# A change to a kernel

A Trainium2 kernel in Tile. Each change is traced through the code before it is run; then its result is given, and at the end why.

## The inputs

From the reference program:

~~~python
D_MODEL = 1024
BATCH = 1
SEQ = 512
DEPTH = 2
EXPAND = 2
D_INNER = EXPAND * D_MODEL
D_POOL = D_INNER // 2
D_SB = D_INNER - D_POOL
POOL_WINDOWS = (2, 4, 8, 16)
N_POOL_GROUPS = len(POOL_WINDOWS)
POOL_GROUP = D_POOL // N_POOL_GROUPS
SB_HEAD_DIM = 64
SB_HEADS = D_SB // SB_HEAD_DIM
SB_BLOCK = 128
CONV_WIDTH = 3
D_CONV = D_INNER
D_IN_EVEN = D_POOL + 3 * D_SB + D_INNER
D_IN_ODD = 3 * D_CONV + D_INNER
N_EVEN = (DEPTH + 1) // 2
N_ODD = DEPTH // 2
EPS = 1e-6
kernel_name = "hybrid_pool_stickbreak_shortconv_adaln"
_drawn_inputs = setup_inputs
def setup_inputs(seed: int = 0) -> dict:
    key = jax.random.key(seed)
    ks = jax.random.split(key, 16)
    f32 = jnp.float32
    D = D_MODEL
    nrm = lambda k, shp, sc: jax.random.normal(k, shp, f32) * sc
    return {
        "x": nrm(ks[0], (BATCH, SEQ, D), 1.0),
        "c": nrm(ks[1], (BATCH, D), 1.0),
        "norm_g": 1.0 + nrm(ks[2], (DEPTH, D), 0.02),
        "ada_w": nrm(ks[3], (DEPTH, D, 3 * D), 0.1 * D ** -0.5),
        "ada_b": nrm(ks[4], (DEPTH, 3 * D), 0.01),
        "even_w_in": nrm(ks[5], (N_EVEN, D, D_IN_EVEN), D ** -0.5),
        "pool_w": nrm(ks[6], (N_EVEN, N_POOL_GROUPS, POOL_GROUP, POOL_GROUP), POOL_GROUP ** -0.5),
        "pool_scale": 1.0 + nrm(ks[7], (N_EVEN, D_POOL), 0.02),
        "even_w_out": nrm(ks[8], (N_EVEN, D_INNER, D), D_INNER ** -0.5),
        "odd_w_in": nrm(ks[9], (N_ODD, D, D_IN_ODD), D ** -0.5),
        "conv_w": nrm(ks[10], (N_ODD, CONV_WIDTH, D_CONV), CONV_WIDTH ** -0.5),
        "conv_b": nrm(ks[11], (N_ODD, D_CONV), 0.01),
        "odd_w_out": nrm(ks[12], (N_ODD, D_INNER, D), D_INNER ** -0.5),
        "final_g": 1.0 + nrm(ks[13], (D,), 0.02),
    }
def setup_inputs(seed=0):
    import zlib
    import numpy as np
    out = dict(_drawn_inputs(seed))
    spreads = {}
    factors = {'ada_b': 2.971, 'pool_scale': 19.607, 'conv_b': 25.831, 'final_g': 7.533}
    for name, (base, spread) in spreads.items():
        noise = np.random.default_rng([zlib.crc32(name.encode()), seed]).standard_normal(out[name].shape)
        drawn = base * np.exp(spread * noise) if base else spread * noise
        out[name] = __import__('jax').numpy.asarray(drawn.astype(out[name].dtype))
    for name, factor in factors.items():
        out[name] = (out[name] * factor).astype(out[name].dtype)
    return out
~~~

## The kernel

This version passes the check below. Lines that stand in the diff are not repeated here, as marked.

~~~python
from contextlib import ExitStack
import concourse.bass as bass
import concourse.tile as tile
from concourse import mybir
from concourse.masks import make_identity
F32 = mybir.dt.float32
F32R = mybir.dt.float32r
AF = mybir.ActivationFunctionType
ALU = mybir.AluOpType
PSUM = bass.MemoryType.PSUM
PE = mybir.EngineType.PE
P = 128
S = 512
D = 1024
KT = D // P
EPS = 1e-6
WINDOWS = (2, 4, 8, 16)
PAD = 16
C_G = 0
C_B = 16
C_PS = 64
C_CW = 72
C_CB = 120
C_FG = 136
C_INV = 144
N_CST = 208
class Trunk:
    def __init__(self, ctx, tc, io):
        self.tc, self.nc, self.io = tc, tc.nc, io
        pool = lambda name, bufs, **kw: ctx.enter_context(tc.tile_pool(name=name, bufs=bufs, **kw))
        self.c1 = pool("c1", 1)
        self.wp = pool("wp", 2)
        self.yp = pool("yp", 9)
        self.ap = pool("ap", 1)
        self.tp = pool("tp", 2)
        self.pm = pool("pm", 3, space=PSUM)
        self.pz = pool("pz", 5, space=PSUM)
        self.units = []
        self.loaded = 0
        self.split_done = 0
# ... lines 41 to 83 stand in the diff
        if part == 1:
            nc.vector.scalar_tensor_tensor(
                col, col, 1.0, self.cst[:, C_G + layer * 8 + kt : C_G + layer * 8 + kt + 1], ALU.add, ALU.mult
# ... lines 87 to 119 stand in the diff
            self.hl[kt][:, sl], t[:, :n], m, self.hh[kt][:, sl].bitcast(F32), ALU.add, ALU.subtract
        )
    def mm3(self, ps, wh, wl, xh, xl, first, last):
        mm = self.nc.tensor.matmul
        mm(ps, wh, xh, start=first, stop=False)
        mm(ps, wh, xl, start=False, stop=False)
        mm(ps, wl, xh, start=False, stop=last)
    def mtile(self):
        wh, wl = self.next_unit()
        ps = self.pm.tile([P, S], F32, tag="m", name="m")
        for k in range(KT):
            c = slice(k * P, (k + 1) * P)
            self.mm3(ps, wh[:, c], wl[:, c], self.hh[k], self.hl[k], k == 0, k == KT - 1)
        return ps
    def ytile(self):
        return (
            self.yp.tile([P, S], F32R, tag="yh", name="yh"),
            self.yp.tile([P, S], F32R, tag="yl", name="yl"),
        )
    def silu_ps(self, ps, tag):
        sg = self.t512(tag)
# ... lines 141 to 157 stand in the diff
        ap = self.ap
        if which == "q":
            qe = ap.tile([P, S], F32R, tag="qe", name="qe")
            qo = ap.tile([P, S], F32R, tag="qo", name="qo")
            nc.scalar.copy(out=qe[lo_half], in_=ps[lo_half])
            nc.scalar.copy(out=qo[hi_half], in_=ps[hi_half])
            nc.vector.tensor_tensor(out=qe[hi_half], in0=ps[lo_half], in1=qe[lo_half].bitcast(F32), op=ALU.subtract)
            nc.vector.tensor_tensor(out=qo[lo_half], in0=ps[hi_half], in1=qo[hi_half].bitcast(F32), op=ALU.subtract)
            self.q = (qe, qo)
        else:
            ks = []
            for own, oth, s in ((lo_half, hi_half, "e"), (hi_half, lo_half, "o")):
                kh = ap.tile([P, S], F32R, tag="kh" + s, name="kh" + s)
                kl = ap.tile([P, S], F32R, tag="kl" + s, name="kl" + s)
                nc.scalar.copy(out=kh[own], in_=ps[own])
                nc.scalar.copy(out=kh[oth], in_=ps[own])
                nc.vector.tensor_tensor(out=kl[own], in0=ps[own], in1=kh[own].bitcast(F32), op=ALU.subtract)
                nc.vector.tensor_tensor(out=kl[oth], in0=ps[own], in1=kh[own].bitcast(F32), op=ALU.subtract)
                ks.append((kh, kl))
            self.k = ks
    ZOFF = {3: 0, 2: 512, 0: 896, 1: 1024}
    TOFF = {0: 0, 1: 512, 3: 896, 2: 1024}
    def attn_z(self, par):
        nc = self.nc
        q = self.q[par]
        kh, kl = self.k[par]
        sw = self.ap.tile([P, 1280], F32, tag="s", name="s", bufs=2)
        fw = self.ap.tile([P, 1281], F32, tag="f", name="f", bufs=2)
        nc.gpsimd.memset(fw[:, 1280:1281], 1.0)
        for blocks in ((3,), (2, 0), (1,)):
            ps = self.pz.tile([P, S], F32, tag="z", name="z")
            o0 = self.ZOFF[blocks[0]]
            for i in blocks:
                n = (i + 1) * P
                o = self.ZOFF[i] - o0
                qs = q[:, i * P : (i + 1) * P]
                nc.tensor.matmul(ps[:, o : o + n], qs, kh[:, :n], start=True, stop=False)
                nc.tensor.matmul(ps[:, o : o + n], qs, kl[:, :n], start=False, stop=True)
            w = sum((i + 1) * P for i in blocks)
            nc.scalar.activation(fw[:, o0 : o0 + w], ps[:, :w], AF.Sigmoid, scale=-0.125)
            nc.scalar.activation(sw[:, o0 : o0 + w], ps[:, :w], AF.Sigmoid, scale=0.125)
            for i in blocks:
                n = (i + 1) * P
                o = self.ZOFF[i]
                d = slice(o + i * P, o + n)
                for t, fill in ((fw, 1.0), (sw, 0.0)):
                    nc.gpsimd.affine_select(
                        out=t[:, d], in_=t[:, d], pattern=[[-1, P]], compare_op=ALU.is_gt,
                        fill=fill, base=0, channel_multiplier=1,
                    )
                r = fw[:, o : o + n][:, ::-1]
                nc.vector.tensor_tensor_scan(r, r, r, 1.0, ALU.mult, ALU.bypass)
        nc.vector.tensor_tensor(out=sw, in0=sw, in1=fw[:, 1:1281], op=ALU.mult)
        return sw
    def attn_t(self, sw):
        nc = self.nc
        ah = self.ap.tile([P, 1280], F32R, tag="ah", name="ah")
        al = self.ap.tile([P, 1280], F32R, tag="al", name="al")
        for cols in ((0,), (1, 3), (2,)):
            ps = self.pz.tile([P, S], F32, tag="z", name="z")
            o0 = self.TOFF[cols[0]]
            for kb in cols:
                for i in range(kb, 4):
                    so = self.ZOFF[i] + kb * P
                    do = self.TOFF[kb] + (i - kb) * P - o0
                    nc.tensor.transpose(ps[:, do : do + P], sw[:, so : so + P], self.ident)
            w = sum((4 - kb) * P for kb in cols)
            self.hilo(ah[:, o0 : o0 + w], al[:, o0 : o0 + w], ps[:, :w])
        return ah, al
    def attn_av(self, head, a):
        vs = self.vs
        ps = self.pm.tile([P, S], F32, tag="m", name="av")
        c = (head % 8) * P
        for n, t in enumerate(a):
            for kb in range(4):
                o = self.TOFF[kb]
                w = (4 - kb) * P
                self.nc.tensor.matmul(
                    ps[:, kb * P :], vs[:, kb, c : c + P], t[:, o : o + w],
                    start=(n == 0 and kb == 0), stop=(n == 1 and kb == 3),
                )
        return ps
    def av_post(self, par, ps, yt):
        nc = self.nc
        own = slice(0, 64) if par == 0 else slice(64, 128)
        oth = slice(64, 128) if par == 0 else slice(0, 64)
        nc.scalar.copy(out=yt[own], in_=ps[oth])
        nc.vector.tensor_tensor(out=yt[own], in0=ps[own], in1=yt[own], op=ALU.add)
    def v_post(self, ps, tb):
        nc = self.nc
        d = self.vs[:, tb].rearrange("p (g c) -> p g c", c=256)
        sp = ps.rearrange("p (g c) -> p g c", c=128)
        nc.scalar.copy(out=d[:, :, 0:64], in_=sp[:, :, 0:64])
        nc.scalar.copy(out=d[:, :, 192:256], in_=sp[:, :, 64:128])
        nc.vector.tensor_tensor(
            out=d[:, :, 64:128], in0=sp[:, :, 0:64], in1=d[:, :, 0:64].bitcast(F32), op=ALU.subtract
        )
        nc.vector.tensor_tensor(
            out=d[:, :, 128:192], in0=sp[:, :, 64:128], in1=d[:, :, 192:256].bitcast(F32), op=ALU.subtract
        )
    def pool_u(self, ps, j):
        nc = self.nc
        w = WINDOWS[j // 2]
        N = S + PAD
        u = self.t512("u", N, 1)
        nc.gpsimd.memset(u[:, :PAD], 0.0)
        nc.scalar.copy(out=u[:, PAD:], in_=ps)
        s, sh, n = u, 1, 0
        while sh < w:
            nx = self.t512("u%d" % (n % 2), N, 1)
            lo = 2 * sh - 1
            nc.gpsimd.tensor_tensor(out=nx[:, lo:], in0=s[:, lo:], in1=s[:, lo - sh : N - sh], op=ALU.add)
            s, sh, n = nx, sh * 2, n + 1
        p = self.t512("t2")
        nc.vector.scalar_tensor_tensor(p, s[:, PAD:], 1.0 / w, u[:, PAD:], ALU.mult, ALU.subtract)
        inv = self.cst[:, C_INV : C_INV + w]
        nc.vector.tensor_tensor(out=s[:, PAD : PAD + w], in0=s[:, PAD : PAD + w], in1=inv, op=ALU.mult)
        nc.vector.tensor_tensor(out=p[:, :w], in0=s[:, PAD : PAD + w], in1=u[:, PAD : PAD + w], op=ALU.subtract)
        h, l = self.ytile()
        self.hilo(h, l, p)
        return h, l
# ... lines 279 to 287 stand in the diff
            t = self.t512("t")
            j = 2 * g + m
            nc.vector.scalar_tensor_tensor(
                t, ps, self.cst[:, C_PS + j : C_PS + j + 1], sgs[m], ALU.mult, ALU.mult
            )
            y = self.ytile()
# ... lines 294 to 373 stand in the diff
                self.mm3v(pv[tb], self.hh[k][:, c], self.hl[k][:, c], wh[:, :512], wl[:, :512], f, l)
            for i in range(3):
                c = slice(512 + i * P, 512 + (i + 1) * P)
                self.mm3(pq[i], wh[:, c], wl[:, c], self.hh[k], self.hl[k], f, l)
        self.qk_post(pq[0], "q")
        self.qk_post(pq[1], "k")
# ... lines 380 to 386 stand in the diff
            st["a"] = self.attn_t(st.pop(("s", p, par)))
        def av(p, par):
            if par == 0:
                st["yt"] = self.t512("yt", bufs=1)
            aps = self.attn_av(2 * p + par, st["a"])
            self.av_post(par, aps, st["yt"])
            if par == 1:
                t = self.t512("t")
                nc.vector.tensor_tensor(out=t, in0=st["yt"], in1=sga.pop(p), op=ALU.mult)
                ya[p] = self.ytile()
# ... lines 397 to 440 stand in the diff
                        wc = slice(kk * 512, (kk + 1) * 512)
                        for tb in range(4):
                            c = slice(tb * P, (tb + 1) * P)
                            self.mm3v(
                                pv[tb], self.hh[k][:, c], self.hl[k][:, c], wh[:, wc], wl[:, wc], k == 0, k == KT - 1
                            )
# ... lines 447 to 481 stand in the diff
            acc = self.t512("t2")
            wc = lambda i: self.cst[:, C_CW + i * 16 + j : C_CW + i * 16 + j + 1]
            nc.vector.tensor_scalar(
                acc, cu[:, PAD:], wc(2), self.cst[:, C_CB + j : C_CB + j + 1], ALU.mult, ALU.add
            )
# ... lines 487 to 515 stand in the diff
    col = lambda a, n: a.reshape(n, P).T
    mt = lambda w, n: w.reshape(KT, P, n, P).transpose(2, 1, 0, 3).reshape(n, P, KT * P)
    a = {}
    a["x"] = f("x")[0].T.reshape(KT, P, S)
    a["c"] = f("c")
    a["ada"] = f("ada_w").transpose(0, 2, 1).reshape(2, 24, P, D)
    w0 = f("even_w_in")[0]
    v = w0[:, 3072:4096]
    sel = np.concatenate([w0[:, :3072], w0[:, 4096:]], axis=1)
    a["w0m"] = mt(sel, 40)
    a["w0s"] = np.concatenate(
        [v[:, :512], w0[:, 1024:1152], w0[:, 2048:2176], w0[:, 5120:5248]], axis=1
    ).reshape(KT, P, 896)
# ... lines 529 to 535 stand in the diff
    a["w1o"] = wo(f("odd_w_out")[0]).reshape(8, P, 2, 1024).transpose(0, 2, 1, 3)
    inv = np.broadcast_to((1.0 / np.arange(1, 17)).astype(np.float32), (P, 16))
    pad = np.zeros((P, N_CST - C_INV - 16), np.float32)
    a["cst"] = np.concatenate(
        [
            col(f("norm_g"), 16), col(f("ada_b"), 48), col(f("pool_scale"), 8), col(f("conv_w"), 48),
            col(f("conv_b"), 16), col(f("final_g"), 8), inv, pad,
        ],
        axis=1,
    )
    return {k: np.ascontiguousarray(t) for k, t in a.items()}
def kernel(**inputs):
# ... lines 548 to 564 stand in the diff
~~~

## The check

Each version is built for the chip and then run in the instruction-level simulator with its race detector on. The run must end, and the outputs must be finite and agree with the reference within bounds. A version can fail by a data race, a semaphore race, a deadlock, NaN or inf, wrong values, a read of memory that it has not written, or a refusal by the build. The simulator fills memory that was never written with NaN and refuses most reads of bytes that still belong to an earlier tile. Tile gives a tile its slot at its first write; tiles of one tag take their slots in the order in which the code first writes them, while other ready work may be reordered; a deadlock over slots is found when the kernel is built.

## Change 1, to the kernel above

~~~diff
--- before.py
+++ after.py
@@ -41,43 +41,48 @@
         self.used = 0
     def t512(self, tag, n=S, bufs=2):
         return self.tp.tile([P, n], F32, tag=tag, name=tag, bufs=bufs)
-    def hilo(self, hi, lo, src, bias=None):
+    def hilo(self, hi, lo, src, eng=None):
         self.nc.scalar.copy(out=hi, in_=src)
-        self.nc.vector.tensor_tensor(out=lo, in0=src, in1=hi.bitcast(F32), op=ALU.subtract)
-    def add_unit(self, src, cols):
-        self.units.append([src, cols, None, None, None])
+        (eng or self.nc.vector).tensor_tensor(out=lo, in0=src, in1=hi.bitcast(F32), op=ALU.subtract)
+    def add_unit(self, src, cols=1024, lo_eng=None):
+        self.units.append(dict(src=src, cols=cols, lo_eng=lo_eng, dst=None))
         return len(self.units) - 1
     def load_upto(self, n):
         while self.loaded < min(n, len(self.units)):
             u = self.units[self.loaded]
-            raw = self.wp.tile([P, 1024], F32, tag="raw", name="raw", bufs=3)
-            self.nc.sync.dma_start(raw[:, : u[1]], u[0])
-            u[2] = raw
+            u["raw"] = self.wp.tile([P, 1024], F32, tag="raw", name="raw", bufs=3)
+            self.nc.sync.dma_start(u["raw"][:, : u["cols"]], u["src"])
             self.loaded += 1
     def split_upto(self, n):
         while self.split_done < min(n, len(self.units)):
             self.load_upto(self.split_done + 1)
             u = self.units[self.split_done]
-            hi = self.wp.tile([P, 1024], F32R, tag="whi", name="whi")
-            lo = self.wp.tile([P, 1024], F32R, tag="wlo", name="wlo")
-            c = u[1]
-            self.hilo(hi[:, :c], lo[:, :c], u[2][:, :c])
-            u[3], u[4] = hi, lo
+            c = u["cols"]
+            if u["dst"] is None:
+                hi = self.wp.tile([P, 1024], F32R, tag="whi", name="whi", bufs=3)
+                lo = self.wp.tile([P, 1024], F32R, tag="wlo", name="wlo", bufs=3)
+            else:
+                hi, lo = u["dst"]
+            with self.tc.high_priority(offset=200):
+                self.hilo(hi[:, :c], lo[:, :c], u["raw"][:, :c], u["lo_eng"])
+            u["w"] = (hi, lo)
             self.split_done += 1
-    def next_unit(self):
+    def next_unit(self, ahead=2):
         i = self.used
         self.split_upto(i + 1)
         self.load_upto(i + 3)
-        self.split_upto(i + 2)
+        self.split_upto(i + 1 + ahead)
+        self.load_upto(i + 4)
         self.used += 1
-        return self.units[i][3], self.units[i][4]
-    def ada_tile(self, layer, part, kt):
-        nc = self.nc
-        j = part * KT + kt
-        raw = self.wp.tile([P, 1024], F32, tag="raw", name="araw", bufs=3)
-        nc.sync.dma_start(raw, self.io["ada"][layer, j])
-        col = self.ada[:, layer * 24 + j : layer * 24 + j + 1]
-        b = C_B + layer * 24 + j
+        return self.units[i]["w"]
+    def ada_load(self, layer, part, kt):
+        raw = self.wp.tile([P, 1024], F32, tag="araw", name="araw", bufs=3)
+        self.nc.sync.dma_start(raw, self.io["ada"][layer, part * KT + kt])
+        return raw
+    def ada_dot(self, layer, part, kt, raw):
+        nc = self.nc
+        col = self.adacol(layer, part, kt)
+        b = C_B + layer * 24 + part * KT + kt
         nc.vector.tensor_tensor_reduce(
             raw, raw, self.cbc, 1.0, self.cst[:, b : b + 1], ALU.mult, ALU.add, col
         )
@@ -87,33 +92,41 @@
             )
         elif part == 2:
             nc.vector.tensor_scalar_add(col, col, 1.0)
+    def ada_next(self, n):
+        for _ in range(min(n, len(self.ada_rest))):
+            a = self.ada_rest.pop(0)
+            self.ada_dot(*a, self.ada_load(*a))
     def adacol(self, layer, part, kt):
         i = layer * 24 + part * KT + kt
         return self.ada[:, i : i + 1]
-    def sumsq(self, ps, kt, sl, first, last):
+    def square(self, kt, sl, out=None):
+        sq = self.t512("t") if out is None else out
         n = sl.stop - sl.start
-        sq = self.t512("t")
         self.nc.scalar.activation(sq[:, :n], self.x[kt][:, sl], AF.Square)
-        self.nc.tensor.matmul(ps[:, :n], self.ones, sq[:, :n], start=first, stop=last)
-    def rstd(self, ps, n):
-        nc = self.nc
-        v = self.t512("t")
-        nc.vector.tensor_scalar(v[:, :n], ps[:, :n], 1.0 / D, EPS, ALU.mult, ALU.add)
-        r = self.t512("t2")
-        nc.vector.reciprocal(r[:, :n], v[:, :n])
-        s = self.t512("rstd", bufs=1)
-        nc.scalar.activation(s[:, :n], r[:, :n], AF.Sqrt)
-        nc.vector.scalar_tensor_tensor(r[:, :n], s[:, :n], -0.5, s[:, :n], ALU.mult, ALU.mult)
-        nc.vector.tensor_tensor(out=r[:, :n], in0=r[:, :n], in1=v[:, :n], op=ALU.mult)
-        nc.vector.scalar_tensor_tensor(s[:, :n], r[:, :n], 1.5, s[:, :n], ALU.add, ALU.mult)
-        return s
+        return sq
+    def colsum(self, ps, t, first, last):
+        self.nc.tensor.matmul(ps, self.ones, t, start=first, stop=last)
+    def rstd(self, ps, sl):
+        nc = self.nc
+        n = sl.stop - sl.start
+        y = self.rs[:, sl]
+        nc.scalar.activation(y, ps, AF.Abs_reciprocal_sqrt, bias=self.eps, scale=1.0 / D)
+        v = self.t512("t")[:, :n]
+        nc.vector.tensor_scalar(v, ps, 1.0 / D, EPS, ALU.mult, ALU.add)
+        r = self.t512("t2")[:, :n]
+        nc.vector.scalar_tensor_tensor(r, y, -0.5, y, ALU.mult, ALU.mult)
+        nc.vector.tensor_tensor(out=r, in0=r, in1=v, op=ALU.mult)
+        nc.vector.scalar_tensor_tensor(y, r, 1.5, y, ALU.add, ALU.mult)
+        return y
+    def preload_rsqrt(self, after):
+        self.nc.scalar.activation(self.junk, after, AF.Abs_reciprocal_sqrt, bias=self.eps, scale=0.0)
     def make_h(self, layer, kt, rstd, sl):
         nc = self.nc
         n = sl.stop - sl.start
         t = self.t512("t")
         m = self.adacol(layer, 0, kt)
         nc.vector.scalar_tensor_tensor(
-            t[:, :n], self.x[kt][:, sl], self.adacol(layer, 1, kt), rstd[:, :n], ALU.mult, ALU.mult
+            t[:, :n], self.x[kt][:, sl], self.adacol(layer, 1, kt), rstd, ALU.mult, ALU.mult
         )
         nc.scalar.activation(self.hh[kt][:, sl], t[:, :n], AF.Identity, bias=m)
         nc.vector.scalar_tensor_tensor(
@@ -141,17 +154,82 @@
         self.nc.scalar.activation(sg, ps, AF.Sigmoid)
         self.nc.vector.tensor_tensor(out=sg, in0=sg, in1=ps, op=ALU.mult)
         return sg
-    def outproj(self, layer, ys, mts):
-        for mt in mts:
-            wh, wl = self.next_unit()
-            ps = self.pm.tile([P, S], F32, tag="m", name="m")
-            n = len(ys)
-            for k, (yh, yl) in enumerate(ys):
-                c = slice(k * P, (k + 1) * P)
-                self.mm3(ps, wh[:, c], wl[:, c], yh, yl, k == 0, k == n - 1)
-            self.nc.vector.scalar_tensor_tensor(
-                self.x[mt], ps, self.adacol(layer, 2, mt), self.x[mt], ALU.mult, ALU.add
-            )
+    def out_mm(self, ps, w, ys, ks, sl=slice(0, S), n=8):
+        wh, wl = w
+        for k in ks:
+            c = slice(k * P, (k + 1) * P)
+            yh, yl = ys[k]
+            self.mm3(ps[:, sl], wh[:, c], wl[:, c], yh[:, sl], yl[:, sl], k == 0, k == n - 1)
+    def x_add(self, layer, mt, ps, sl=slice(0, S)):
+        x = self.x[mt][:, sl]
+        self.nc.vector.scalar_tensor_tensor(x, ps[:, sl], self.adacol(layer, 2, mt), x, ALU.mult, ALU.add)
+    def mbank(self):
+        return self.pm.tile([P, S], F32, tag="m", name="m")
+    def zbank(self):
+        return self.pz.tile([P, S], F32, tag="z", name="zb")
+    def outproj(self, layer, ys, hook=None):
+        for mt in range(8):
+            w = self.next_unit()
+            ps = self.mbank()
+            self.out_mm(ps, w, ys, range(8))
+            self.x_add(layer, mt, ps)
+            if hook:
+                hook(mt)
+    def outproj_norm(self, layer, ys, late=None):
+        acc = []
+        full, ha, hb = slice(0, S), slice(0, 256), slice(256, S)
+        def post(mt, ps):
+            self.x_add(layer, mt, ps)
+            if mt == 0:
+                acc.append(self.square(mt, full, self.t512("yt", bufs=1)))
+            else:
+                sq = self.square(mt, full)
+                self.nc.vector.tensor_tensor(out=acc[0], in0=acc[0], in1=sq, op=ALU.add)
+        first = 0
+        if late:
+            w0, w1 = self.next_unit(), self.next_unit(1)
+            p0, p1 = self.mbank(), self.mbank()
+            self.out_mm(p0, w0, ys, range(7))
+            late(0)
+            self.out_mm(p1, w1, ys, range(7))
+            late(1)
+            self.out_mm(p0, w0, ys, (7,))
+            post(0, p0)
+            self.out_mm(p1, w1, ys, (7,))
+            post(1, p1)
+            first = 2
+        for mt in range(first, 6):
+            w = self.next_unit()
+            ps = self.mbank()
+            self.out_mm(ps, w, ys, range(8))
+            post(mt, ps)
+        w6, w7 = self.next_unit(), self.next_unit()
+        p6, p7 = self.mbank(), self.mbank()
+        self.out_mm(p6, w6, ys, range(8), ha)
+        self.x_add(layer, 6, p6, ha)
+        s6 = self.square(6, ha, self.t512("u0", S + PAD, 1))
+        self.out_mm(p7, w7, ys, range(8), ha)
+        self.x_add(layer, 7, p7, ha)
+        s7 = self.square(7, ha, self.t512("u1", S + PAD, 1))
+        sa = self.zbank()[:, :256]
+        self.out_mm(p6, w6, ys, range(5), hb)
+        self.colsum(sa, acc[0][:, ha], True, False)
+        self.colsum(sa, s6[:, :256], False, False)
+        self.colsum(sa, s7[:, :256], False, True)
+        self.out_mm(p6, w6, ys, range(5, 8), hb)
+        ra = self.rstd(sa, ha)
+        self.x_add(layer, 6, p6, hb)
+        s6b = self.square(6, hb, self.t512("u0", S + PAD, 1))
+        self.out_mm(p7, w7, ys, range(8), hb)
+        self.x_add(layer, 7, p7, hb)
+        s7b = self.square(7, hb, self.t512("u1", S + PAD, 1))
+        def second():
+            sb = self.zbank()[:, :256]
+            self.colsum(sb, acc[0][:, hb], True, False)
+            self.colsum(sb, s6b[:, :256], False, False)
+            self.colsum(sb, s7b[:, :256], False, True)
+            return self.rstd(sb, hb)
+        return ra, second
     def qk_post(self, ps, which):
         nc = self.nc
         lo_half, hi_half = slice(0, 64), slice(64, 128)
@@ -279,9 +357,9 @@
     def pool_group(self, g, ps_in, sgs):
         nc = self.nc
         ys = []
-        wh, wl = self.pw
+        wh, wl = self.next_unit()
         for m in range(2):
-            ps = self.pm.tile([P, S], F32, tag="m", name="m")
+            ps = self.mbank()
             for k in range(2):
                 c = slice(k * 256 + m * P, k * 256 + (m + 1) * P)
                 self.mm3(ps, wh[:, c], wl[:, c], ps_in[k][0], ps_in[k][1], k == 0, k == 1)
@@ -294,80 +372,98 @@
             self.hilo(y[0], y[1], t)
             ys.append(y)
         return ys
-    def load_pw(self, g):
-        raw = self.wp.tile([P, 1024], F32, tag="raw", name="praw", bufs=3)
-        self.nc.sync.dma_start(raw[:, :512], self.io["pw"][g])
-        h = self.tp.tile([P, 512], F32R, tag="pwh", name="pwh", bufs=1)
-        l = self.tp.tile([P, 512], F32R, tag="pwl", name="pwl", bufs=1)
-        self.hilo(h, l, raw[:, :512])
-        self.pw = (h, l)
     def run(self):
         nc, io, tc = self.nc, self.io, self.tc
         c1 = self.c1
-        self.cbc = c1.tile([P, D], F32, name="cbc")
-        nc.sync.dma_start(self.cbc, io["c"].broadcast_to([P, D]))
+        crow = self.wp.tile([P, 1024], F32, tag="araw", name="crow", bufs=3)[0:1]
+        nc.sync.dma_start(crow, io["c"])
         self.x = [c1.tile([P, S], F32, name="x%d" % k) for k in range(KT)]
         for k in range(KT):
             nc.sync.dma_start(self.x[k], io["x"][k])
-        self.cst = c1.tile([P, N_CST], F32, name="cst")
-        nc.sync.dma_start(self.cst, io["cst"])
         self.ident = c1.tile([P, P], F32, name="ident")
         make_identity(nc, self.ident)
         self.ones = c1.tile([P, P], F32, name="ones")
         nc.vector.memset(self.ones, 1.0)
+        self.eps = c1.tile([P, 1], F32, name="eps")
+        nc.vector.memset(self.eps, EPS)
+        self.rs = c1.tile([P, S], F32, name="rs")
+        self.junk = c1.tile([P, 1], F32, name="junk")
+        self.cst = c1.tile([P, N_CST], F32, name="cst")
+        self.cbc = c1.tile([P, D], F32, name="cbc")
         self.ada = c1.tile([P, 48], F32, name="ada_cols")
         self.hh = [c1.tile([P, S], F32R, name="hh%d" % k) for k in range(KT)]
         self.hl = [c1.tile([P, S], F32R, name="hl%d" % k) for k in range(KT)]
-        sg = self.wp.tile([P, 1024], F32, tag="raw", name="csg", bufs=3)
-        nc.scalar.activation(sg, self.cbc, AF.Sigmoid)
-        nc.vector.tensor_tensor(out=self.cbc, in0=self.cbc, in1=sg, op=ALU.mult)
         with tc.manual_schedule(engines={PE}):
+            for i in range(2):
+                cs = slice(i * 512, (i + 1) * 512)
+                pc = self.zbank()
+                nc.tensor.matmul(pc, self.ones[0:1, :], crow[:, cs], start=True, stop=True)
+                nc.scalar.activation(self.cbc[:, cs], pc, AF.Sigmoid)
+                nc.vector.tensor_tensor(out=self.cbc[:, cs], in0=self.cbc[:, cs], in1=pc, op=ALU.mult)
+            self.preload_rsqrt(self.cbc[:, 1023:1024])
             self.layer0()
             self.layer1()
-            self.final()
+    POOLS = (6, 7, 4, 5, 2, 3, 0, 1)
     def plan_l0(self):
         io = self.io
         for k in range(KT):
-            self.add_unit(io["w0s"][k], 896)
+            self.add_unit(io["w0s"][k], 896, self.nc.gpsimd)
         self.seq = []
-        U, Q, K, GP, GA = 0, 8, 16, 24, 32
+        base = {"u": 0, "q": 8, "k": 16, "gp": 24, "ga": 32}
         def m(kind, j):
             self.seq.append((kind, j))
-            base = {"u": U, "q": Q, "k": K, "gp": GP, "ga": GA}[kind]
-            self.add_unit(io["w0m"][base + j], 1024)
+            self.add_unit(io["w0m"][base[kind] + j])
+        def pg(g):
+            self.seq.append(("pg", g))
+            self.add_unit(io["pw"][g], 512)
         for p in range(8):
             if p:
-                m("q", p), m("k", p), m("ga", p)
-            m("u", p), m("gp", p)
+                m("q", p), m("k", p)
+                if p % 2 == 0:
+                    pg(self.POOLS[p - 1] // 2)
+                m("ga", p)
+            m("u", self.POOLS[p]), m("gp", self.POOLS[p])
             if p == 4:
                 self.seq.append(("v", 1))
                 for i in range(4):
-                    self.add_unit(io["w0v"][i], 1024)
+                    self.add_unit(io["w0v"][i])
                 self.seq.append(("out", 0))
                 for mt in range(8):
-                    self.add_unit(io["w0o"][mt, 0], 1024)
+                    self.add_unit(io["w0o"][mt, 0])
+        pg(0)
         self.seq.append(("out", 1))
         for mt in range(8):
-            self.add_unit(io["w0o"][mt, 1], 1024)
+            self.add_unit(io["w0o"][mt, 1])
     def layer0(self):
         nc, io = self.nc, self.io
         self.plan_l0()
+        self.plan_l1()
         full = slice(0, S)
-        ps = self.pm.tile([P, S], F32, tag="m", name="ss")
+        ps = self.zbank()
         for k in range(KT):
-            self.sumsq(ps, k, full, k == 0, k == KT - 1)
-        self.ada_tile(0, 0, 0)
-        self.ada_tile(0, 1, 0)
-        rstd = self.rstd(ps, S)
+            sq = self.square(k, full)
+            if k in (0, 2, 4):
+                prev = sq
+                continue
+            if k in (1, 3, 5):
+                nc.vector.tensor_tensor(out=sq, in0=sq, in1=prev, op=ALU.add)
+            self.colsum(ps, sq, k == 1, k == KT - 1)
+        todo = [(0, part, k) for k in range(KT) for part in (0, 1)]
+        raws = [self.ada_load(*todo[i]) for i in range(2)]
+        nc.sync.dma_start(self.cst, io["cst"])
+        rstd = self.rstd(ps, full)
         self.vs = self.ap.tile([P, 4, 1024], F32R, tag="vs", name="vs")
-        pv = [self.pz.tile([P, S], F32, tag="z", name="pv") for _ in range(4)]
-        pq = [self.pm.tile([P, S], F32, tag="m", name="pq") for _ in range(3)]
+        pv = [self.zbank() for _ in range(4)]
+        pq = [self.mbank() for _ in range(3)]
         for k in range(KT):
-            if k + 1 < KT:
-                self.ada_tile(0, 0, k + 1)
-                self.ada_tile(0, 1, k + 1)
+            self.split_upto(k + 1)
+            for part in (0, 1):
+                i = 2 * k + part
+                self.ada_dot(*todo[i], raws[i])
+                if i + 2 < 2 * KT:
+                    raws.append(self.ada_load(*todo[i + 2]))
             self.make_h(0, k, rstd, full)
-            wh, wl = self.next_unit()
+            wh, wl = self.next_unit(1)
             f, l = k == 0, k == KT - 1
             for tb in range(4):
                 c = slice(tb * P, (tb + 1) * P)
@@ -380,7 +476,7 @@
         sga = {0: self.silu_ps(pq[2], "sga")}
         for tb in range(4):
             self.v_post(pv[tb], tb)
-        ada_rest = [(0, 2, k) for k in range(KT)] + [(1, pt, k) for pt in range(3) for k in range(KT)]
+        self.ada_rest = [(0, 2, k) for k in range(KT)] + [(1, pt, k) for pt in range(3) for k in range(KT)]
         ya, yp, pin, sgp = {}, {}, {}, {}
         st = {}
         def tr(p, par):
@@ -397,44 +493,41 @@
                 self.hilo(ya[p][0], ya[p][1], t)
         def z(p, par):
             st[("s", p, par)] = self.attn_z(par)
-        def poolg(g):
-            self.load_pw(g)
-            yp[2 * g], yp[2 * g + 1] = self.pool_group(g, (pin[2 * g], pin[2 * g + 1]), (sgp[2 * g], sgp[2 * g + 1]))
+        p = 0
         for kind, j in self.seq:
             if kind == "q":
+                p = j
                 self.qk_post(self.mtile(), "q")
                 tr(j - 1, 0)
             elif kind == "k":
                 self.qk_post(self.mtile(), "k")
                 av(j - 1, 0)
-                if j % 2 == 0:
-                    poolg(j // 2 - 1)
+            elif kind == "pg":
+                if j == 0:
+                    tr(7, 0)
+                yp[2 * j], yp[2 * j + 1] = self.pool_group(
+                    j, (pin[2 * j], pin[2 * j + 1]), (sgp[2 * j], sgp[2 * j + 1])
+                )
             elif kind == "ga":
                 sga[j] = self.silu_ps(self.mtile(), "sga")
                 tr(j - 1, 1)
                 z(j, 0)
             elif kind == "u":
-                if j == 0:
+                if p == 0:
                     z(0, 0)
                 pin[j] = self.pool_u(self.mtile(), j)
-                z(j, 1)
-                if j:
-                    av(j - 1, 1)
-                for a in ada_rest[:4]:
-                    self.ada_tile(*a)
-                ada_rest = ada_rest[4:]
+                z(p, 1)
+                if p:
+                    av(p - 1, 1)
+                if p < 5:
+                    self.ada_next(2)
             elif kind == "gp":
                 sgp[j] = self.silu_ps(self.mtile(), "sgp")
-                if j == 7:
-                    tr(7, 0)
-                    av(7, 0)
-                    tr(7, 1)
-                    poolg(3)
-                    av(7, 1)
             elif kind == "v":
                 self.vs = self.ap.tile([P, 4, 1024], F32R, tag="vs", name="vs")
-                pv = [self.pz.tile([P, S], F32, tag="z", name="pv") for _ in range(4)]
+                pv = [self.zbank() for _ in range(4)]
                 for i in range(4):
+                    self.ada_next(2)
                     wh, wl = self.next_unit()
                     for kk in range(2):
                         k = 2 * i + kk
@@ -447,35 +540,59 @@
                 for tb in range(4):
                     self.v_post(pv[tb], tb)
             else:
-                g = j
-                ys = [yp[4 * g + i] for i in range(4)] + [ya[4 * g + i] for i in range(4)]
-                self.outproj(0, ys, range(8))
+                if j == 0:
+                    ys = [yp[i] for i in self.POOLS[:4]] + [ya[i] for i in range(4)]
+                    self.outproj(0, ys, lambda mt: self.ada_next(1))
+                else:
+                    def late(i):
+                        if i == 0:
+                            av(7, 0)
+                            tr(7, 1)
+                        else:
+                            av(7, 1)
+                            ys[7] = ya[7]
+                            self.preload_rsqrt(st["yt"][:, 0:1])
+                            vs = self.ap.tile([P, 4, 1024], F32R, tag="vs", name="vw")
+                            for i in range(2):
+                                self.units[self.l1_first + i]["dst"] = (vs[:, 2 * i], vs[:, 2 * i + 1])
+                    ys = [yp[i] for i in self.POOLS[4:]] + [ya[4 + i] for i in range(3)] + [None]
+                    self.ra, self.second = self.outproj_norm(0, ys, late)
     def mm3v(self, ps, hh, hl, wh, wl, first, last):
         mm = self.nc.tensor.matmul
         mm(ps, hh, wh, start=first, stop=False)
         mm(ps, hh, wl, start=False, stop=False)
         mm(ps, hl, wh, start=False, stop=last)
-    def layer1(self):
-        nc, io = self.nc, self.io
-        full = slice(0, S)
+    def plan_l1(self):
+        io = self.io
+        self.l1_first = len(self.units)
         for g in range(2):
             for j in range(8 * g, 8 * g + 8):
                 for part in (1, 2, 3, 0):
-                    self.add_unit(io["w1m"][part * 16 + j], 1024)
+                    self.add_unit(io["w1m"][part * 16 + j])
             for mt in range(8):
-                self.add_unit(io["w1o"][mt, g], 1024)
-        ps = self.pm.tile([P, S], F32, tag="m", name="ss")
-        for k in range(KT):
-            self.sumsq(ps, k, full, k == 0, k == KT - 1)
-        rstd = self.rstd(ps, S)
-        for k in range(KT):
-            self.make_h(1, k, rstd, full)
+                self.add_unit(io["w1o"][mt, g])
+    def layer1(self):
+        nc = self.nc
+        ha, hb = slice(0, 256), slice(256, S)
+        ra = self.ra
+        ws = [self.next_unit() for _ in range(4)]
+        pj = [self.mbank() for _ in range(2)] + [self.zbank() for _ in range(2)]
+        for half, sl in enumerate((ha, hb)):
+            for k in range(KT):
+                self.make_h(1, k, ra, sl)
+                c = slice(k * P, (k + 1) * P)
+                for (wh, wl), ps in zip(ws, pj):
+                    self.mm3(ps[:, sl], wh[:, c], wl[:, c], self.hh[k][:, sl], self.hl[k][:, sl], k == 0, k == KT - 1)
+                if half == 0 and k == 2:
+                    rb = self.second()
+            ra = rb
         ys = []
         for j in range(16):
-            pc = self.mtile()
+            get = (lambda: pj.pop(0)) if j == 0 else self.mtile
+            pc = get()
             gc = self.t512("t")
             nc.scalar.copy(out=gc, in_=pc)
-            pu = self.mtile()
+            pu = get()
             cu = self.t512("u", S + PAD, 1)
             nc.gpsimd.memset(cu[:, :PAD], 0.0)
             nc.vector.tensor_tensor(out=cu[:, PAD:], in0=pu, in1=gc, op=ALU.mult)
@@ -487,29 +604,32 @@
             for i in (1, 0):
                 o = PAD - 2 + i
                 nc.vector.scalar_tensor_tensor(acc, cu[:, o : o + S], wc(i), acc, ALU.mult, ALU.add)
-            pg = self.mtile()
+            pg = get()
             sg = self.t512("sga")
             nc.scalar.activation(sg, pg, AF.Silu)
-            pb = self.mtile()
+            pb = get()
             nc.vector.tensor_tensor(out=acc, in0=acc, in1=pb, op=ALU.mult)
             nc.vector.tensor_tensor(out=acc, in0=acc, in1=sg, op=ALU.mult)
             y = self.ytile()
             self.hilo(y[0], y[1], acc)
             ys.append(y)
-            if j % 8 == 7:
-                self.outproj(1, ys[j - 7 : j + 1], range(8))
-    def final(self):
-        nc = self.nc
-        ps = self.pm.tile([P, S], F32, tag="m", name="ss")
-        for k in range(KT):
-            self.sumsq(ps, k, slice(0, S), k == 0, k == KT - 1)
-        rstd = self.rstd(ps, S)
-        for k in range(KT):
-            o = self.t512("t")
-            nc.vector.scalar_tensor_tensor(
-                o, self.x[k], self.cst[:, C_FG + k : C_FG + k + 1], rstd, ALU.mult, ALU.mult
-            )
-            nc.sync.dma_start(self.io["out"][k], o)
+            self.ada_next(1)
+            if j == 7:
+                self.outproj(1, ys)
+                ys = []
+        self.preload_rsqrt(sg[:, 0:1])
+        ra, second = self.outproj_norm(1, ys)
+        for half, sl in enumerate((ha, hb)):
+            if half:
+                ra = second()
+            for q in range(2):
+                o = self.ap.tile([P, 4, 256], F32, tag=("s", "f")[q], name="o", bufs=2)
+                for i in range(4):
+                    k = 4 * q + i
+                    nc.vector.scalar_tensor_tensor(
+                        o[:, i], self.x[k][:, sl], self.cst[:, C_FG + k : C_FG + k + 1], ra, ALU.mult, ALU.mult
+                    )
+                nc.sync.dma_start(self.io["out"][half, q], o)
 def _layout(inp):
     import numpy as np
     f = lambda n: np.asarray(inp[n])
@@ -529,7 +649,8 @@
     a["w0v"] = v[:, 512:].reshape(4, 2, P, 512).transpose(0, 2, 1, 3).reshape(4, P, 1024)
     wo = lambda w: w.reshape(16, P, 8, P).transpose(2, 1, 0, 3)
     w0o = wo(f("even_w_out")[0])
-    order = [0, 1, 2, 3, 8, 9, 10, 11, 4, 5, 6, 7, 12, 13, 14, 15]
+    pools = list(Trunk.POOLS)
+    order = pools[:4] + [8, 9, 10, 11] + pools[4:] + [12, 13, 14, 15]
     a["w0o"] = w0o[:, :, order].reshape(8, P, 2, 1024).transpose(0, 2, 1, 3)
     a["pw"] = f("pool_w")[0].reshape(4, 2, P, 256).transpose(0, 2, 1, 3).reshape(4, P, 512)
     a["w1m"] = mt(f("odd_w_in")[0], 64)
@@ -548,17 +669,17 @@
     import numpy as np
     import concourse.bacc as bacc
     from concourse.bass_utils import run_bass_kernel_spmd
-    nc = bacc.Bacc("TRN2", target_bir_lowering=False, num_devices=1)
+    nc = bacc.Bacc("TRN2", target_bir_lowering=False, num_devices=1, dynamic_dma_scratch_size=1024)
     a = _layout(inputs)
     arrays = {"in_" + k: v for k, v in a.items()}
     io = {
         k: nc.dram_tensor("in_" + k, v.shape, mybir.dt.from_np(v.dtype), kind="ExternalInput").ap()
         for k, v in a.items()
     }
-    io["out"] = nc.dram_tensor("out", (KT, P, S), F32, kind="ExternalOutput").ap()
+    io["out"] = nc.dram_tensor("out", (2, 2, P, 4, 256), F32, kind="ExternalOutput").ap()
     with tile.TileContext(nc) as tc:
         with ExitStack() as ctx:
             Trunk(ctx, tc, io).run()
     r = run_bass_kernel_spmd(nc, [arrays], core_ids=[0])
-    o = np.asarray(r.results[0]["out"]).reshape(D, S)
-    return np.ascontiguousarray(o.T).reshape(1, S, D)
+    o = np.asarray(r.results[0]["out"]).transpose(0, 4, 1, 3, 2)
+    return np.ascontiguousarray(o).reshape(1, S, D)
~~~

### Trace

1. Hunks in order.
   - `hilo` takes an engine in place of `bias`.
   - Units become dicts with an optional `dst`. Tags `whi`/`wlo` go from 2 to 3 slots, and splits run up to two units ahead.
   - `ada_tile` splits into `ada_load` (tag `araw`, 3 slots) and `ada_dot`.
   - `rstd` uses Abs_reciprocal_sqrt into `self.rs`.
   - `outproj` is rebuilt, and `outproj_norm` works in column halves and reuses tags `yt`, `u0`, `u1`.
   - Pool weights become units, and the pool order is `POOLS`.
   - `c` is broadcast by a K=1 matmul.
   - Two layer-1 weight units land in the old `vs` slot.
   - Layer 1's first four products run by halves.
   - The output layout changes, and the DMA scratch shrinks to 1024.

2. Space, in bytes per partition.
   - c1: x, hh and hl 49152, ident and ones 1024, rs 2048, cst 832, cbc 4096, ada 192, eps and junk 64 when padded: 57408.
   - wp: 4 tags × 3 × 4096 = 49152. yp: 18 × 2048 = 36864.
   - ap: qe/qo 4096, kh/kl 8192, s 10240, f 2 × 5152 = 10304, ah/al 10240, vs 16384: 59456.
   - tp: t 4096, t2 4096, u, u0 and u1 6336, yt 2048, sga 4096, sgp 4096: 24768.
   - The sum is 227648. The Trainium skill's SBUF page gives 224 KiB active minus the DMA scratch; with 1024 scratch that leaves 228352. It fits by a few hundred bytes. All printed DMAs are issued by `nc.sync`, so the small software ring is not used by them.
   - PSUM remains 3 + 5 = 8 banks.

3. Broadcast of `c`. `crow` is row 0 of an `araw` tile, filled by the DMA. `matmul(pc, self.ones[0:1, :], crow[:, cs])` has K=1 and gives 128 copies over 512 columns, one bank. `ones` is memset earlier. Sigmoid writes `cbc`, and the multiply takes one PSUM input, `pc`. Both halves are filled before `preload_rsqrt(self.cbc[:, 1023:1024])`. With `scale=0.0` and bias EPS its result is finite, and it goes only to `junk`.

4. First norm. k=0 is kept; k=1 adds it and starts the sum. k=2 and k=4 are kept, k=3 and k=5 add and accumulate, k=6 accumulates alone, and k=7 stops. All eight squares count once. Tag `t` has two slots: k=2 takes k=0's slot after the add, so nothing circular arises. The Newton step is y(1.5 − 0.5vy²), with v = ps/D + EPS, which is right for 1/√v.

5. Are ada columns ready? `todo[2k+part]` is (0, part, k), and both dots precede `make_h(0, k, ...)`. `cst` is loaded before the first dot. The remaining 32 go 2 each for p=0..4 (10), 8 in `v`, and 8 in output 0: 26. The eight (0,2,k) are done before output 0. The layer-1 parts 0 and 1 end at 24. The last six go in j=0..5, before `outproj(1, ys)` at j=7. Every column is written before it is read.

6. Does unit order match use? p=0: u6, gp6; p=1: q, k, ga, u7, gp7; p=2: q, k, pg3, ga, u4, gp4; p=4: pg2, then u2, gp2, v, out 0; p=6: pg1; the end: pg0, out 1. Units and `seq` are appended together. Output 0 uses pools 6, 7, 4, 5 and `ya` 0..3; `order` gives the same rows. Output 1 uses 2, 3, 0, 1 and `ya` 4..7, also equal.

7. Do nine `yh` slots suffice? At pg2 the live tiles are ya0, yp6, yp7, pin4, ya1, pin5, ya2, yp4, yp5: nine. Then pin4 and pin5 are released, and pin2 and ya3 bring it to nine again. At pg0: ya4, yp2, yp3, ya5, ya6, pin0, pin1, yp0, yp1, nine; the pins go before ya7. The count is full but never ten.

8. The late path, with L = `l1_first`. Unit L−8 splits through L−6, three slots; `next_unit(1)` adds none. The first PE writes of tag `m` are p0, av(7,0), p1, av(7,1). Three banks hold p0, p1 and one av bank, which av_post frees between the two. p0's k=7 product then uses `ys[7]`, set in `late(1)` from `ya[7]`. No other start touches p0's bank, so its open sum keeps its bits.

9. Are the `dst` fields set before the split? L's split is called at the `next_unit` for w6 (i=L−2), and L+1's at w7. `late(1)` ran earlier, so both use `vw`. Its slot is free once the av(7,1) products, already emitted, have finished; Tile orders the first write after that.

10. Layer 1 holds four units: f and f+1 in `vw`, f+2 and f+3 in `whi` slots. The fourth call splits to f+5: f+4 takes the third slot, and f+5 must wait for f+2. Is that a cycle? The f+2 products need `hh`, `hl` and already split weights, none of which depend on f+5. Only PE is manually scheduled, so the ScalarE and VectorE work of `make_h` can go ahead of the blocked split. The wait ends when f+2's products end.

11. Halves. p6's left half finishes and `x_add(layer, 6, p6, ha)` is emitted before the right half starts in the same bank. Per the Trainium skill's PSUM page, a new start clears only bits, so the finished data stay. Tile serialises the same-bank read and write, which also keeps the PSUM page's collision away. `sa` sums acc, s6 and s7; `s6b` in `u0` waits for that colsum, which comes earlier on PE. `second()` reads acc, s6b and s7b before `yt`, `u0` or `u1` is rewritten. It writes `rs[:, hb]` after k=2 of the left half, and `ra = rb` switches only afterward. Banks then: two `m`, two `z` and `sb`, inside the pools.

12. `pj` pops pc, pu, pg, pb in the order of parts 1, 2, 3, 0. The final `o` is 4096 bytes in tags of 5120 or more. `transpose(0, 4, 1, 3, 2)` gives (half, s, q, i, p): row half·256+s, column (4q+i)·128+p, matching x's layout. GpSimd's `lo` split reads only SBUF `raw` and `hi`.

13. Weighing. No fault was followed to an end. The remaining doubts are the small margin in step 2, any allocation outside the printed lines, and acceptance of Abs_reciprocal_sqrt, on which the Trainium skill does not say. The riskiest new access is the split of layer-1 units into `vw`, closed by `self.units[self.l1_first + i]["dst"] = ...` running before w6's `next_unit`. A pass is forecast.

Verdict before the run: it passes the check (chance of passing: 80 in 100).

### Result

The version passed the check.

## Why change 1 passed

A near version deadlocked:

~~~text
DeadlockException: Deadlock detected!
Tile u_4542 (needed by I-4543, InstMemset from kernel.py::597) is waiting for a slot of tag 'u' (without tag= or offset=, a tile's tag is its name) of pool 'tp' (bufs=1); all of that tag's slots are held by u_4459.
Tile whi_4180 (needed by I-4182, InstTensorCopy from kernel.py::45) is waiting for a slot of tag 'whi' (without tag= or offset=, a tile's tag is its name) of pool 'wp' (bufs=3); all of that tag's slots are held by whi_4162, whi_4168, whi_4174.
[cut]
~~~

From that version to this one:

~~~diff
--- before.py
+++ after.py
@@ -208,8 +208,8 @@
         self.out_mm(p6, w6, ys, range(8), ha)
         self.x_add(layer, 6, p6, ha)
-        s6 = self.square(6, ha)
+        s6 = self.square(6, ha, self.t512("u0", S + PAD, 1))
         self.out_mm(p7, w7, ys, range(8), ha)
         self.x_add(layer, 7, p7, ha)
-        s7 = self.square(7, ha)
+        s7 = self.square(7, ha, self.t512("u1", S + PAD, 1))
         sa = self.zbank()[:, :256]
         self.out_mm(p6, w6, ys, range(5), hb)
@@ -220,8 +220,8 @@
         ra = self.rstd(sa, ha)
         self.x_add(layer, 6, p6, hb)
-        s6b = self.square(6, hb)
+        s6b = self.square(6, hb, self.t512("u0", S + PAD, 1))
         self.out_mm(p7, w7, ys, range(8), hb)
         self.x_add(layer, 7, p7, hb)
-        s7b = self.square(7, hb)
+        s7b = self.square(7, hb, self.t512("u1", S + PAD, 1))
         def second():
             sb = self.zbank()[:, :256]
~~~

The tightest place is the stretch between `outproj_norm` and `second()`. `s6b` and `s7b` are written at the end of layer 0, but they are read only by the colsums in `second()`, which layer 1 calls under `if half == 0 and k == 2`. Before that, `make_h` asks for three tiles `t = self.t512("t")`, and tag `t` has two slots. PE is under `tc.manual_schedule`, so those colsums stand behind the products of k = 0, 1 and 2, which need `hh` and `hl` from `make_h`.

In the near version `self.square(6, hb)` and `self.square(7, hb)` took both `t` slots. The first `make_h` then waits for colsums that wait for it. `self.t512("u0", S + PAD, 1)` and the same with `u1` keep both squares out of `t`.

The printed message does not name `t`; that row is likely in the cut part. Its two rows fit as consequences. `whi_4180` is likely the fourth layer-1 weight split into `whi` (unit f+5 of step 10), waiting for products that never run, and `u_4542` is likely the second `cu`, behind the first. The deciding rule is slot reuse after release, from the message, and PE order, from the code.

The call at the end of layer 1 is milder: no new `t` tile is asked for before `second()`.

On a chip. No chip run of this version is shown, and a pass in the simulator leaves that open.

The trace in hindsight. The forecast held, but the decisive slot question was only half asked. Step 11 comes nearest: it places `s6b` in `u0` and has `second()` read `s6b` and `s7b` before `yt`, `u0` or `u1` is rewritten. It does not ask why these squares are not in `t`, nor count the three `make_h` tiles asked for first. Step 10 tests `whi` for a cycle and leaves out the `t` tiles of `make_h`; its scheduling claim for ScalarE and VectorE is partly an inference. Step 13 names `vw` as riskiest, which the near run does not bear out.

Recounted, the 227648 bytes hold, as do the nine `yh` slots and 26 ada columns. The result settles the doubts about space and Abs_reciprocal_sqrt for build and simulator only.

To carry over. When a reduction's last reads move into a deferred function, list the tiles it keeps alive, and count the new tiles of the same tag that must be written before it runs on an in-order PE queue.
